# A change to a kernel

A Trainium2 kernel in raw Bass. Each change is traced through the code before it is run; then its result is given, and at the end why.

## The inputs

From the reference program:

~~~python
D_MODEL = 1024
BATCH = 1
SEQ = 256
DEPTH = 1
CHUNK = 64
Q_BLOCK = 128
NORM_EPS = 1e-6
MLA_HEADS = 8
MLA_Q_RANK = 384
MLA_KV_RANK = 256
MLA_NOPE = 64
MLA_ROPE = 32
MLA_QK_DIM = MLA_NOPE + MLA_ROPE
MLA_V = 64
ROPE_THETA = 10000.0
FOX_HEADS = 8
FOX_HEAD_DIM = 64
FOX_WIDTH = FOX_HEADS * FOX_HEAD_DIM
SSM_HEADS = 16
SSM_HEAD_DIM = 64
SSM_INNER = SSM_HEADS * SSM_HEAD_DIM
SSM_GROUPS = 2
SSM_STATE = 128
SSM_CONV = 4
SSM_XBC = SSM_INNER + 2 * SSM_GROUPS * SSM_STATE
D_FF = 2816
FFN_CONV = 3
N_BRANCH = 3
MLA_OUT = MLA_HEADS * MLA_V
MLA_IN = MLA_Q_RANK + MLA_KV_RANK + MLA_ROPE
FOX_IN = 3 * FOX_WIDTH + FOX_HEADS
SSM_IN = SSM_INNER + SSM_XBC + SSM_HEADS
GATE_IN = N_BRANCH * D_MODEL
D_IN = MLA_IN + FOX_IN + SSM_IN + GATE_IN
DEPTH_2 = 2
HEAD_DIM = 64
N_SB_HEADS = 12
SB_WIDTH = N_SB_HEADS * HEAD_DIM
N_MEM_HEADS = 4
MEM_WIDTH = N_MEM_HEADS * HEAD_DIM
MEM_TOKENS = 256
MIX_WIDTH = SB_WIDTH + MEM_WIDTH
POOL_WINDOWS = (2, 4, 8, 16)
SB_BLOCK = 128
def setup_inputs(seed=0):
    out = dict(first_inputs(seed))
    for name, value in second_inputs(seed + 1).items():
        if name != "x":
            out[name + "_2"] = value
    return out
def setup_inputs(seed=0):
    import zlib
    import numpy as np
    out = dict(_drawn_inputs(seed))
    spreads = {}
    factors = {'norm_mix_g': 3.321,
     'b_gate': 8.0,
     'mla_q_norm_g': 8.0,
     'mla_kv_norm_g': 8.0,
     'mla_q_gain': 8.0,
     'mla_k_gain': 8.0,
     'fox_q_gain': 8.0,
     'fox_k_gain': 8.0,
     'ssm_conv_b': 7.439,
     'ssm_D': 45.055,
     'ssm_norm_g': 5.024,
     'norm_ffn_g': 3.937,
     'ffn_conv_b': 8.0,
     'mem_norm_2': 8.0,
     'a_norm_mix_2': 3.907,
     'a_scale_2': 3.93,
     'a_w_mem_kv_2': 2.728,
     'a_norm_ffn_2': 3.438,
     'kv_norm_2': 14.472,
     'b_norm_mix_2': 8.0,
     'b_w_mem_kv_2': 2.925,
     'b_norm_ffn_2': 10.427}
    for name, (base, spread) in spreads.items():
        noise = np.random.default_rng([zlib.crc32(name.encode()), seed]).standard_normal(out[name].shape)
        drawn = base * np.exp(spread * noise) if base else spread * noise
        out[name] = __import__('jax').numpy.asarray(drawn.astype(out[name].dtype))
    for name, factor in factors.items():
        out[name] = (out[name] * factor).astype(out[name].dtype)
    return out
~~~

## The kernel

This version passes the check below. Parts that the changes do not touch are left out, as marked.

~~~python
from collections import Counter
from contextlib import ExitStack
import numpy as np
import concourse.bass as bass
from concourse import mybir
ALU = mybir.AluOpType
ACT = mybir.ActivationFunctionType
AX_X = mybir.AxisListType.X
F32 = mybir.dt.float32
I32 = mybir.dt.int32
F32R = mybir.dt.float32r
P = 128
S = 256
TT = S // P
DM = 1024
KC = DM // P
# ... lines 17 to 28 left out
NFF = FF // P
# ... lines 30 to 38 left out
RING = 4
SLOT = KC * 2 * P
HALF = NFF // 2
# ... lines 42 to 44 left out
def constants():
    at, parts = {}, []
# ... lines 47 to 49 left out
    zero = 0 * one
# ... lines 51 to 92 left out
def parameters(i):
    at, parts = {}, []
# ... lines 95 to 165 left out
    if stage in ("uk", "uv"):
# ... lines 167 to 176 left out
def order():
    def norm(name):
        return [(k, name, i) for i in range(4) for k in ("sq", "ns")] + [("nm", name)]
    def late(name, groups):
        per = len(groups) // 4
        out = []
        for i in range(4):
            out += groups[per * i:per * i + per] + [("sq", name, i)]
            if i:
                out.insert(len(out) - 1 - (per > 1), ("ns", name, i - 1))
# ... lines 187 to 195 stand in the diff
    up = [("g", "uq", n) for n in range(4)] + [("g", "uk", n) for n in range(4)]
    up += [("g", "uv", 0), ("g", "uv", 1)]
    for t, g in enumerate(up):
        st += [g] + ([("sq", f"m{t}")] if t < 8 else []) + ([("nm", f"m{t - 1}")] if 1 <= t <= 8 else [])
        st += [("rope", t - 2)] if t >= 2 else []
# ... lines 201 to 242 left out
STEPS = order()
WIDE = {"x1": 4, "mem": 8, "ssm": 4, "ffn1": 4, "mixa": 4, "ffna": 4, "mixb": 8, "ffnb": 4, "last": 8}
LATE = ("ssm", "ffn1", "mixa", "ffna", "mixb", "ffnb")
# ... lines 246 to 248 left out
def number(steps):
    group, load, last, s_use, t_use, o_use, normed, split = {}, {}, {}, {}, {}, {}, {}, {}
# ... lines 251 to 254 left out
        key = load_key(stage, i)
        keys = [(stage, 2 * i), key] if stage[:4] == "down" else [key]
        for key in keys:
# ... lines 258 to 264 left out
    for s in steps:
# ... lines 266 to 268 left out
            for j in range(NFF):
                one(f"up{s[1]}", j)
        if s[0] in ("rope", "cb", "A") or (s[0] == "nm" and s[1] not in WIDE) or \
                (s[0] == "ns" and s[2] == (3 if s[1] == "ssm" else 0)):
# ... lines 273 to 279 stand in the diff
            o_use[s[1], s[2] // 2] = no
            no += 1
        if s[0] == "nm":
            normed[s[1]] = nn
            nn += NORMS[s[1]][3]
    return group, load, last, s_use, t_use, o_use, normed, split
NORM_AT = {s[1]: n for n, s in enumerate(s for s in STEPS if s[0] == "nm")}
FFN_BASE = {"1": 0, "a": NFF, "b": 2 * NFF}
SMALL = [f"f{n}" for n in range(4)] + [f"m{n}" for n in range(8)]
SOFTMAX = ("fox", "mla", "mema", "memb")
GROUP, LOAD, LAST, S_USE, T_USE, O_USE, NORMED, SPLITS = number(STEPS)
def tanh_uses(steps):
    ends, count = [], 0
    for s in steps:
        if s[0] == "g" and s[1] == "gate" and s[2] < 8:
            ends.append(("brm", s[2]) if s[2] < 4 else ("brf", s[2] - 4))
        elif s[0] == "g" and s[1] in ("xbc", "z"):
            count += 1
            ends.append(count)
    return ends
TANHS = tanh_uses(STEPS)
BY_LOAD = {n: k for k, n in LOAD.items()}
BY_SPLIT = {n: k for k, n in SPLITS.items()}
HALVES = {k: n for n, k in enumerate(k for k in LOAD if k[0][:4] == "down" and k[1] % 2 == 0)}
# ... lines 304 to 313 stand in the diff
GROUP_OF = {}
for _k, _g in GROUP.items():
# ... lines 316 to 321 stand in the diff
            return ctx.enter_context(nc.sbuf_tensor(name, shape, dt))
        def sem(name):
            return ctx.enter_context(nc.semaphore(name))
        ring = sb("ring", [P, RING, SLOT])
        w_hi = sb("w_hi", [P, 2, SLOT], F32R)
        w_lo = sb("w_lo", [P, 2, SLOT], F32R)
        cst = sb("cst", [P, cst_in.shape[1]])
        par = sb("par", [P, par_in.shape[1]])
# ... lines 330 to 337 left out
        fdt = sb("fdt", [P, 4, 48])
# ... lines 339 to 347 left out
        st = sb("st", [P, 2, 8])
        acc = sb("acc", [P, 2, 2 * S])
        sg = sb("sg", [P, 2, 2 * S])
        def zone():
            z = ExitStack()
            return z, lambda name, shape, dt=F32: z.enter_context(nc.sbuf_tensor(name, shape, dt))
# ... lines 354 to 361 left out
        mem = zb("mem", [P, KC, S])
# ... lines 363 to 366 left out
        trig = merged[:, 0:4, :].rearrange("p (a c) t -> p a (c t)", a=2)
# ... lines 368 to 370 left out
        prod = lnv
        xtok = fqk[:, :, :].rearrange("p (t c) s -> p t (c s)", t=2)
        yssm = mqk[:, 0:8, :]
        gates3 = mqk[:, 8:16, :]
# ... lines 375 to 401 left out
        banks = [ctx.enter_context(nc.psum_tensor(f"bank{b}", [P, 512], F32)) for b in range(RING)]
        Sb = [ctx.enter_context(nc.psum_tensor(f"S{b}", [P, 512], F32)) for b in range(2)]
        Tb = ctx.enter_context(nc.psum_tensor("T", [P, 512], F32))
        Ob = ctx.enter_context(nc.psum_tensor("O", [P, 512], F32))
        const_in = sem("const_in")
        x_here = [sem(f"x_here{i}") for i in range(4)]
        mem_here, pos_here = sem("mem_here"), sem("pos_here")
        landed = [sem(f"landed{b}") for b in range(RING)]
        grouped = sem("grouped")
        evacuated = [sem(f"evacuated{b}") for b in range(RING)]
        s_done, t_done, o_done = sem("s_done"), sem("t_done"), sem("o_done")
        s_free = [sem("s_free0"), sem("s_free1")]
        t_free, o_free = sem("t_free"), sem("o_free")
        squared, rstd_ready, normed = sem("squared"), sem("rstd_ready"), sem("normed")
        act_seq, dve_seq = sem("act_seq"), sem("dve_seq")
        stick_done = sem("stick_done")
        weighted = sem("weighted")
        summed = sem("summed")
        angles, trig_ready = sem("angles"), sem("trig_ready")
        f_y, f_e, f_u, f_l, f_ready = sem("f_y"), sem("f_e"), sem("f_u"), sem("f_l"), sem("f_ready")
        small_ready = sem("small_ready")
        half_ready = sem("half_ready")
        roped = sem("roped")
        decay_ready = sem("decay_ready")
        masked, exped, probs = sem("masked"), sem("exped"), sem("probs")
        headed = sem("headed")
# ... lines 428 to 434 stand in the diff
        half_done = sem("half_done")
        sq_read = sem("sq_read")
        t_ready, xh_ready = sem("t_ready"), sem("xh_ready")
        hid_t, hid_high = sem("hid_t"), sem("hid_high")
        cst2_here = sem("cst2_here")
        tapped = sem("tapped")
        stored = sem("stored")
        padded = sem("padded")
        def C(name, a=0, b=None):
            o, n = cst_at[name]
            which = cst
            if o >= cst.shape[1]:
                which, o = cst2, o - cst.shape[1]
            return which[:, o + a:o + (n if b is None else b)]
        def Cp(name, p0, p1, a=0, b=None):
            o, n = cst_at[name]
            return cst[p0:p1, o + a:o + (n if b is None else b)]
# ... lines 452 to 497 left out
        def used(key):
            return (half_done, HALVES[key] + 1) if key in HALVES else (grouped, LAST[key] + 1)
        def sums_bank(name):
            return Tb if name == "ssm" else Sb[S_USE["nm", name] % 2]
# ... lines 502 to 507 stand in the diff
        @block.sync
        def _(sp):
            sp.dma_start(pos[NOPE:QK, :], pos_in).then_inc(pos_here, 16)
            sp.dma_start(par[:, :], par_in).then_inc(const_in, 16)
# ... lines 512 to 516 left out
            def load(key):
                n = LOAD[key]
                src = w["ukv" if key[0] == "ukv" else key[0]][key[1]]
                if n >= RING:
                    before = BY_LOAD[n - RING]
                    sp.wait_ge(*((lo_ready, SPLITS[before] + 1) if before in SPLITS else used(before)))
                sp.dma_start(ring[:, n % RING, 0:src.shape[-1]], src).then_inc(landed[n % RING], 16)
            def ffn_loads(name):
                stage = f"up{name}"
                src, n0, q0 = w[stage], LOAD[stage, 0], SPLITS[stage, 0]
                for j in range(RING):
                    load((stage, j))
                with sp.Fori(1, NFF // RING) as it:
                    for u in range(RING):
                        sp.wait_ge(lo_ready, it * RING + (q0 + u - RING + 1))
                        sp.dma_start(ring[:, (n0 + u) % RING, :],
                                     src[bass.ds(it * RING + u, 1), :, :].rearrange("o p n -> (o p) n"))\
                          .then_inc(landed[(n0 + u) % RING], 16)
                for j in range(NFF // RING * RING, NFF):
                    load((stage, j))
            for s in STEPS:
                if s == ("sq", "mem", 0):
                    sp.dma_start(flat(mem[:, :, :]), mem_in).then_inc(mem_here, 16)
# ... lines 540 to 554 left out
        def _(pe):
# ... lines 556 to 562 left out
            def t_bank(s):
                if T_USE[s] >= 1:
                    pe.wait_ge(t_free, T_USE[s])
                return Tb
            def have(stage, i):
                g = GROUP[stage, i]
                pe.wait_ge(evacuated[g % RING], g // RING + 1)
# ... lines 570 to 573 left out
            def split_parts(key):
                pe.wait_ge(lo_ready, SPLITS[key] + 1)
                q = SPLITS[key] % 2
                return w_hi[:, q, :], w_lo[:, q, :]
            def three(out, w_of, x_of, ks, wait=None, stationary=True, whole=True):
# ... lines 579 to 588 left out
            def feature3(stage, i, wide, parts, first=None, xs=None):
                xs = xs or (xh, xl)
                W = split_parts(load_key(stage, i))
                b = banks[GROUP[stage, i] % RING]
                for m, (c0, width) in enumerate(parts):
                    last = three(b[0:width, m * S:m * S + S],
                                 lambda a, k: W[a][:, k * wide + c0:k * wide + c0 + width],
                                 lambda a, k: xs[a][:, k, :], range(KC), first if m == 0 else None)
                return last
            def token3(stage, i, wide, first=None, xs=None):
                xs = xs or (xh, xl)
                W = split_parts(load_key(stage, i))
                b = banks[GROUP[stage, i] % RING]
                for tt in range(TT):
                    last = three(b[:, tt * wide:(tt + 1) * wide], lambda a, k: W[a][:, k * wide:(k + 1) * wide],
                                 lambda a, k: xs[a][:, k, tt * P:(tt + 1) * P], range(KC),
                                 first if tt == 0 else None, stationary=False)
                return last
# ... lines 607 to 622 left out
            def after(norm):
                if norm == "mixb":
                    return lambda k: (normed, NORMED[norm] + k // 2 * 2 + 1)
                by = 1 if norm in ("mem", "cq", "ckv") else 2
                return lambda k: (normed, NORMED[norm] + k // by + 1)
            two = [(0, P, 0), (P, P, 0)]
            two3 = [(0, P), (P, P)]
            def group(stage, i):
                g = GROUP[stage, i]
                key = load_key(stage, i)
                u = LOAD[key]
                if key not in SPLITS:
                    pe.wait_ge(landed[u % RING], 16 * (u // RING + 1))
                if g >= RING:
# ... lines 637 to 643 stand in the diff
                    last = feature3(stage, i, P + QK, [(0, P), (P, QK)])
# ... lines 645 to 657 stand in the diff
                    o = i % 2 * 2 * QK
                    last = feature_major(stage, i, W, 3, UQ_W // 2, [(o, QK, 0), (o + QK, QK, 0)],
                                         lambda k: cqkv[:, k, :], after("cq") if i == 0 else None)
                elif stage == "uk":
                    last = feature_major(stage, i, W, 2, DM, [(2 * i * P, NOPE, 0), ((2 * i + 1) * P, NOPE, 0)],
                                         lambda k: cqkv[:, 3 + k, :], after("ckv") if i == 0 else None)
                elif stage == "uv":
                    b = banks[g % RING]
                    Wv = W[:, 0:2 * DM].rearrange("p (k h d) -> p k h d", k=2, h=8)
                    for tt in range(TT):
# ... lines 668 to 717 left out
            def ffn(name):
                g0, q0 = GROUP["up" + name, 0], SPLITS["up" + name, 0]
                def up(u, it):
                    g, q = g0 + u, q0 + u
                    pe.wait_ge(lo_ready, it * RING + (q + 1))
                    pe.wait_ge(evacuated[g % RING], it + g // RING)
# ... lines 724 to 752 left out
            def norm_sums(s):
# ... lines 754 to 760 left out
                if name in SMALL:
                    lhs = C("blk") if width == 64 else Cp("ones", 0, QK, 0, QK)
                    half = SMALL.index(name) % 2
# ... lines 764 to 811 left out
            def turn(s):
# ... lines 813 to 831 left out
                    last = nc.tensor.transpose(b[:, j * P:(j + 1) * P], pr[:, r, c * P:(c + 1) * P], C("ident"))
                last.then_inc(t_done, 1)
            def values(s):
# ... lines 835 to 838 left out
                if k in SOFTMAX:
                    pe.wait_ge(t_free, T_USE["C", k, h] + 1)
# ... lines 841 to 851 left out
                if k == "ssd" and h == 0:
                    pe.wait_ge(t_free, T_USE["xt", 3] + 1)
# ... lines 854 to 863 left out
            for s in STEPS:
# ... lines 865 to 884 left out
                elif s[0] == "xt":
                    b = t_bank(s)
                    pe.wait_ge(finished, 6)
                    for j in range(4):
# ... lines 889 to 894 stand in the diff
                    for tt in range(TT):
                        last = nc.tensor.transpose(b[:, tt * P:(tt + 1) * P], rstd[:, tt * P:(tt + 1) * P], C("ident"))
                    last.then_inc(t_done, 1)
# ... lines 898 to 904 left out
        def _(act):
# ... lines 906 to 909 left out
            def own(ins):
                n["seq"] += 1
                ins.then_inc(act_seq, 1)
                act.wait_ge(act_seq, n["seq"])
            def got(stage, i):
                g = GROUP[stage, i]
                act.wait_ge(grouped, g + 1)
                return banks[g % RING], evacuated[g % RING]
            def high(raw, q, wait_landed, wait_used=None):
# ... lines 919 to 927 stand in the diff
            def group(stage, i):
                if stage == "brs":
                    for j in {0: [], 3: [2, 3]}.get(i, [i - 1]):
# ... lines 931 to 942 stand in the diff
                    pair = b[:, :].rearrange("p (a t) -> p a t", a=2)
                    if stage == "min2":
                        kr = b[NOPE:QK, S:2 * S].unsqueeze(1).to_broadcast([ROPE, 8, S])
                        A(cqkv[:, 4, :], b[:, 0:S], ACT.Copy)
                        A(mqk[NOPE:QK, 8:16, :], kr, ACT.Copy).then_inc(free, 1)
                        return
                    if stage == "kv":
                        for tt in range(TT):
                            last = A(v_sb[:, tt, i * S:(i + 1) * S], b[:, tt * S:(tt + 1) * S], ACT.Identity,
                                     bias=C("zero"), scale=rT[:, tt:tt + 1])
                        last.then_inc(free, 1)
# ... lines 954 to 962 left out
                    A(to, pair, ACT.Copy).then_inc(free, 1)
                elif stage in ("xbc", "z", "gate"):
                    b, free = got(stage, i)
                    r = n["fin"] % 2
                    if stage != "gate" or i < 8:
                        if n["fin"] >= 2:
# ... lines 969 to 971 left out
                            else:
                                act.wait_ge(evacuated[GROUP[end] % RING], GROUP[end] // RING + 1)
                        n["fin"] += 1
                    if stage == "xbc":
                        if i == 0:
                            act.wait_ge(half_ready, 1)
                        for m in range(2):
                            c = 2 * i + m
                            last = A(acc[:, r, m * S:(m + 1) * S], b[:, m * S:(m + 1) * S], ACT.Identity,
                                     bias=halves[:, 24 + c:25 + c], scale=half_tap(c, 3))
                        last.then_inc(lin, 1)
                        splits(GROUP[stage, i])
                        act.wait_ge(free, GROUP[stage, i] // RING + 1)
                        A(sg[:, r, :], acc[:, r, :], ACT.Tanh, bias=C("zero")).then_inc(tanhed, 1)
                    elif stage == "z":
                        A(sg[:, r, :], b[:, :], ACT.Tanh, bias=C("zero"), scale=0.5)
                        A(flat(zs[:, 2 * i:2 * i + 2, :]), b[:, :], ACT.Identity, bias=C("zero"), scale=0.5)\
                            .then_inc(free, 1)
                    else:
# ... lines 991 to 994 left out
                        last.then_inc(free, 1)
            def input_ready(name, i):
# ... lines 997 to 1008 left out
                elif name in ("ffna", "mixa", "mixb", "last"):
                    before = {"ffna": "outa", "mixa": "down1", "mixb": "downa", "last": "downb"}[name]
# ... lines 1011 to 1021 left out
            def squares(name, i=None):
# ... lines 1023 to 1031 left out
                if name in SMALL:
# ... lines 1033 to 1037 left out
                    A(sqr[0:p, m % 2 * 2 * S:(m % 2 + 1) * 2 * S].rearrange("p (c t) -> p c t", c=ch), src[:, :, :],
                      ACT.Square, bias=Cp("zero", 0, p)).then_inc(squared, 1)
# ... lines 1040 to 1042 left out
                if i is None:
                    A(sqr[0:p, 0:ch * S].rearrange("p (c t) -> p c t", c=ch), src[:, 0:ch, :], ACT.Square,
                      bias=Cp("zero", 0, p)).then_inc(squared, 1)
                    return
                if i >= 2:
                    act.wait_ge(sq_read, 3 * n["wide"] + i - 1)
                A(sqr[:, i % 2 * 2 * S:(i % 2 + 1) * 2 * S], flat(src[:, 2 * i:2 * i + 2, :]), ACT.Square,
# ... lines 1050 to 1060 stand in the diff
                    act.wait_ge(rstd_ready, NORM_AT[name])
                cols = 2 * S if name in SMALL else S
                A(lnv[0:p, 0:cols], sums_bank(name)[0:p, 0:cols], ACT.Ln, bias=Cp("eps", 0, p),
                  scale=1.0 / width).then_inc(s_free[u % 2], 1)
# ... lines 1065 to 1071 stand in the diff
                    .then_inc(rstd_ready, 1)
                if name == "x1":
                    for i in range(4):
                        act.wait_ge(t_ready, i + 1)
                        A(flat(xh[:, 2 * i:2 * i + 2, :]), sqr[:, i % 2 * 2 * S:(i % 2 + 1) * 2 * S], ACT.Copy)\
                            .then_inc(xh_ready, 1)
            def head_exp(s):
# ... lines 1079 to 1082 left out
                if k == "ssd":
# ... lines 1084 to 1087 left out
                    A(pr[:, r, 0:384], b[:, 0:384], ACT.Exp, bias=C("zero")).then_inc(s_free[u % 2], 1)
                elif k == "sb":
# ... lines 1090 to 1096 left out
                    A(log, log, ACT.Ln, bias=C("one")).then_inc(exped, 1)
                else:
# ... lines 1099 to 1103 left out
                    for j, (a, e) in enumerate(edges):
                        last = A(pr[:, r, a:e], b[:, a:e] if memory else sc[:, r, a:e], ACT.Exp,
                                 bias=st[:, r, j:j + 1], scale=SC64 if memory else 1.0,
                                 accum_out=st[:, r, 2 + j:3 + j])
                    last.then_inc(s_free[u % 2] if memory else exped, 1)
            def head_turn(s):
# ... lines 1110 to 1117 left out
                act.wait_ge(t_done, T_USE[s] + 1)
                cols = 512 if k in ("mema", "memb") else 384
                A(pT[:, r, 0:cols], Tb[:, 0:cols], ACT.Copy).then_inc(t_free, 1)
            def stick_exp(s):
# ... lines 1122 to 1126 left out
                A(pT[:, h % 2, 0:384], pr[:, h % 2, 0:384], ACT.Exp, bias=C("zero")).then_inc(weighted, 1)
            def head_out(s):
# ... lines 1129 to 1133 left out
                A(head_io(k, h)[3], Ob[:, 0:S], ACT.Copy).then_inc(headed, 1)
            def ffn(name):
                conv = name == "1"
                g0, n0, q0 = GROUP["up" + name, 0], LOAD["up" + name, 0], SPLITS["up" + name, 0]
                def up(j, u, it):
                    g = g0 + u
                    bank, free = banks[g % RING], evacuated[g % RING]
                    r = u % 2
                    def parts():
                        if isinstance(j, int) and j + 2 >= NFF:
                            splits(g0 + j)
                            return
# ... lines 1146 to 1153 stand in the diff
                            act.wait_ge(up_hid, it * RING + (u - 1))
                        for m in range(2):
                            o = par_at["ffn_conv"] + 4 * m
# ... lines 1157 to 1163 stand in the diff
                        A(sg[:, r, 0:S], acc[:, r, 0:S], ACT.Silu, bias=C("zero")).then_inc(up_silu, 1)
                for j in range(RING):
                    up(j, j, 0)
                with act.Fori(1, NFF // RING) as it:
                    for u in range(RING):
                        up(it * RING + u, u, it)
# ... lines 1170 to 1173 left out
            A(expA[:, :], par[:, par_at["A_log"]:par_at["A_log"] + 2 * SSM_H], ACT.Exp, bias=C("zero"))\
                .then_inc(small_ready, 1)
            for s in STEPS:
# ... lines 1177 to 1185 left out
                elif s[0] == "sq":
# ... lines 1187 to 1189 left out
                elif s[0] == "xt":
                    i = s[1]
                    act.wait_ge(t_done, T_USE[s] + 1)
                    for c in range(2):
# ... lines 1194 to 1199 stand in the diff
                    act.wait_ge(t_free, T_USE[s] + 1)
                elif s[0] == "B":
                    head_exp(s)
                elif s[0] == "E":
# ... lines 1204 to 1209 left out
        def _(dve):
            n = Counter()
            V = nc.vector
            stt = V.scalar_tensor_tensor
            def own(ins):
                n["seq"] += 1
                ins.then_inc(dve_seq, 1)
                dve.wait_ge(dve_seq, n["seq"])
            def got(stage, i):
                g = GROUP[stage, i]
                dve.wait_ge(grouped, g + 1)
                return banks[g % RING], evacuated[g % RING]
# ... lines 1222 to 1244 stand in the diff
                dve.wait_ge(f_e, 1)
                V.tensor_scalar(u, e, 1.0, None, ALU.add).then_inc(f_u, 1)
                dve.wait_ge(f_l, 1)
                own(stt(u, u, -1.0, e, ALU.add, ALU.subtract))
                own(V.tensor_tensor(l, l, u, ALU.subtract))
                own(stt(y, y, 0.0, l, ALU.max, ALU.add))
                y3 = y.rearrange("p (t c) -> p t c", t=2)
                V.tensor_scalar(logf[:, :, 0:FOX_H], y3[:, :, 0:FOX_H], -1.0, None, ALU.mult)
                dve.wait_ge(small_ready, 1)
                stt(adt[:, :, :], y3[:, :, FOX_H:24], -1.0, expA[:, :].rearrange("p (t h) -> p t h", t=2),
                    ALU.mult, ALU.mult).then_inc(f_ready, 1)
# ... lines 1256 to 1281 left out
            def merged_low(i):
                dve.wait_ge(merged_hi, i + 1)
                V.tensor_tensor(flat(merged_l[:, 2 * i:2 * i + 2, :]), pair(merged, i),
                                flat(merged_h[:, 2 * i:2 * i + 2, :]), ALU.subtract).then_inc(merged_lo, 1)
            def factor(wide, p=P):
                return rstd[0:p, 0:S].unsqueeze(1).to_broadcast([p, 2, wide])
            def group(stage, i):
# ... lines 1289 to 1294 left out
                if stage in ("uq", "uk"):
                    b, free = got(stage, i)
                    p, c = (QK, 2 * i) if stage == "uq" else (NOPE, 8 + 2 * i)
                    V.tensor_copy(mqk[0:p, c:c + 2, :], b[0:p, :].rearrange("p (a t) -> p a t", a=2)).then_inc(free, 1)
                    return
                if stage in ("qma", "qmb", "kk", "qq", "pool"):
                    b, free = got(stage, i)
                    p = POOL_C if stage == "pool" else P
                    whole, c = {"qma": (qma_, 0), "qmb": (qm, 0), "kk": (qk_sb, 6 + 2 * i), "qq": (qk_sb, 2 * i),
                                "pool": (None, 0)}[stage]
                    to = padu[0:POOL_C, 0, :, 16:16 + S] if whole is None else whole[:, c:c + 2, :]
                    if stage == "pool":
                        if i == 0:
                            dve.wait_ge(padded, 1)
                        else:
                            dve.wait_ge(pooled_s, i)
# ... lines 1311 to 1317 stand in the diff
                    n["fin"] += 1
                    dve.wait_ge(lin, i + 1)
                    for tap in (2, 1, 0):
                        late = 3 - tap
                        for m in range(2):
                            part = acc[:, r, m * S + late:(m + 1) * S]
                            ins = stt(part, b[:, m * S:(m + 1) * S - late], half_tap(2 * i + m, tap),
                                      part, ALU.mult, ALU.add)
                            if m == 1 and tap:
                                own(ins)
                    ins.then_inc(free, 1)
                    splits(GROUP[stage, i])
                    dve.wait_ge(tanhed, i + 1)
                    stt(pair(xbc, i), sg[:, r, :], 1.0, acc[:, r, :], ALU.add, ALU.mult).then_inc(finished, 1)
                elif stage == "z":
                    r = n["fin"] % 2
                    n["fin"] += 1
                    copied(stage, i)
                    stt(pair(zs, i), sg[:, r, :], 1.0, pair(zs, i), ALU.add, ALU.mult).then_inc(finished, 1)
                elif stage == "gate":
# ... lines 1338 to 1345 stand in the diff
                            dve.wait_ge(roped, 8)
                        stt(pair(merged, i), gate, 1.0, b[:, :], ALU.add, ALU.mult).then_inc(free, 1)
# ... lines 1348 to 1358 stand in the diff
                            ins.then_inc(merged_s, 1)
                            if i == 3:
                                merged_low(3)
                                splits(GROUP[stage, i])
                        else:
                            own(ins)
                elif stage == "outa" or stage[:4] == "down":
                    b, free = got(stage, i)
                    V.tensor_tensor(x[:, i, :], x[:, i, :], b[:, 0:S], ALU.add).then_inc(free, 1)
                elif stage in ("out1", "outb"):
                    b, free = got(stage, i)
                    stt(pair(x, i), b[:, :], 0.5 if stage == "out1" else 1.0, pair(x, i), ALU.mult, ALU.add)\
                        .then_inc(free, 1)
# ... lines 1372 to 1387 left out
                elif stage == "wg":
                    b, free = got(stage, i)
# ... lines 1390 to 1393 left out
                    last.then_inc(free, 1)
            def low_parts(name, i):
                if name not in LATE:
                    return
                for gain, hi, lo in split_to(name):
                    n["xl"] += 1
                    dve.wait_ge(xh_ready, 4 + n["xl"])
                    for c in (2 * i, 2 * i + 1):
# ... lines 1402 to 1409 stand in the diff
                ch, p, _, ops = NORMS[name]
                if ops == 1:
                    stt(flat(src), flat(src), Pm(gain, 0, 0, p), rstd[0:p, :], ALU.mult, ALU.mult)\
                        .then_inc(normed, 1)
                    return
                if name in LATE:
                    return
                if name == "x1":
                    def rest(i):
                        dve.wait_ge(xh_ready, i + 1)
                        V.tensor_tensor(pair(xl, i), sqr[:, i % 2 * 2 * S:(i % 2 + 1) * 2 * S], pair(xh, i),
                                        ALU.subtract).then_inc(normed, 1)
# ... lines 1422 to 1435 left out
            def head_probs(s):
# ... lines 1437 to 1459 left out
                else:
                    dve.wait_ge(s_done, u + 1)
                    if k in ("mema", "memb"):
                        own(V.tensor_reduce(st[:, r, 0:2], b[:, :].rearrange("p (a t) -> p a t", a=2), AX_X, ALU.max,
                                            negate=True))
                        V.tensor_scalar(st[:, r, 0:2], st[:, r, 0:2], SC64, None, ALU.mult).then_inc(masked, 1)
                        dve.wait_ge(s_free[u % 2], u // 2 + 1)
                        edges = [(0, S), (S, 2 * S)]
                    else:
                        stt(sc[:, r, 0:384], b[:, 0:384], SC64 if k == "fox" else SC_MLA,
                            C("m_fox" if k == "fox" else "m_mla"), ALU.mult, ALU.add).then_inc(s_free[u % 2], 1)
# ... lines 1471 to 1490 left out
            def head_out(s):
# ... lines 1492 to 1497 left out
                stt(yssm[:, c, :], xbc[:, c, :], Pm("ssm_D", c), Ob[:, 0:S], ALU.mult, ALU.add).then_inc(headed, 1)
                dve.wait_ge(headed, O_USE[k, c] + 1)
                V.tensor_tensor(yssm[:, c, :], yssm[:, c, :], zs[:, c, :], ALU.mult).then_inc(summed, 1)
            def ffn(name):
                conv = name == "1"
                g0, n0, q0 = GROUP["up" + name, 0], LOAD["up" + name, 0], SPLITS["up" + name, 0]
                base = FFN_BASE[name]
                def up(j, u, it):
                    g = g0 + u
                    bank, free = banks[g % RING], evacuated[g % RING]
                    r = u % 2
                    def parts():
# ... lines 1510 to 1520 stand in the diff
                            late = 2 - tap
                            for m in range(2):
                                o = par_at["ffn_conv"] + 4 * m + tap
                                part = acc[:, r, m * S + late:(m + 1) * S]
                                ins = stt(part, y[:, m * S:(m + 1) * S - late], par[:, bass.ds(j * 8 + o, 1)],
                                          part, ALU.mult, ALU.add)
# ... lines 1527 to 1535 stand in the diff
                    dve.wait_ge(hid_t, it * RING + (base + u + 1))
                    hi, lo = hid_parts(j)
                    V.tensor_copy(hi, h).then_inc(hid_high, 1)
                    dve.wait_ge(hid_high, it * RING + (base + u + 1))
                    V.tensor_tensor(lo, h, hi, ALU.subtract).then_inc(up_hid, 1)
                with dve.Fori(0, NFF // RING) as it:
                    for u in range(RING):
                        up(it * RING + u, u, it)
# ... lines 1544 to 1546 left out
            for o, name, wide in ((0, "b_gate", 24), (24, "ssm_conv_b", N_XBC), (24 + N_XBC, "ssm_conv_w", 4 * N_XBC)):
                last = V.tensor_scalar(halves[:, o:o + wide], par[:, par_at[name]:par_at[name] + wide], 0.5, None,
                                       ALU.mult)
            last.then_inc(half_ready, 1)
            for s in STEPS:
                if s[0] == "g":
# ... lines 1553 to 1558 stand in the diff
                    low_parts(*s[1:])
                    if s[1:] == ("mixa", 3):
                        V.memset(padu[:, :, :, 0:16], 0.0).then_inc(padded, 1)
                elif s[0] == "nm":
                    norm_apply(s)
                elif s[0] == "rope":
# ... lines 1565 to 1576 left out
                    V.tensor_tensor(part, part, tg[rows, 0, :], ALU.add).then_inc(roped, 1)
# ... lines 1578 to 1589 left out
        def _(pool):
# ... lines 1591 to 1607 left out
            def up(j, u, it):
# ... lines 1609 to 1611 left out
                pool.wait_ge(up_silu, it * RING + (u + 1))
                Q.tensor_tensor(h, sg[:, r, 0:S], acc[:, r, S:2 * S], ALU.mult).then_inc(hid_t, 1)
                pool.wait_ge(hid_t, it * RING + (u + 1))
                Q.tensor_copy(hi, h).then_inc(hid_high, 1)
                pool.wait_ge(hid_high, it * RING + (u + 1))
                Q.tensor_tensor(lo, h, hi, ALU.subtract).then_inc(up_hid, 1)
# ... lines 1618 to 1626 left out
def kernel(**inputs):
# ... lines 1628 to 1633 left out
    par_at, par = parameters(i)
# ... lines 1635 to 1646 left out
    got = r.results[0]["out_0"]
    return got.reshape(P, KC, S).transpose(2, 1, 0).reshape(1, S, DM)
~~~

## The check

Each version is built for the chip and then run in the instruction-level simulator with its race detector on. The run must end, and the outputs must be finite and agree with the reference within bounds. A version can fail by a data race, a semaphore race, a deadlock, NaN or inf, wrong values, a read of memory that it has not written, or a refusal by the build. The simulator fills memory that was never written with NaN and refuses most reads of bytes that still belong to an earlier tile.

## Change 1, to the kernel above

~~~diff
--- before.py
+++ after.py
@@ -187,9 +187,9 @@
         return out
     def down(n):
         return [("g", f"down{n}", c) for c in range(KC)]
-    st = [("trig",)] + norm("x1") + [("g", "fdt", 0)]
-    st += [("g", "min", 0)] + norm("mem") + [("g", "min", 1), ("g", "min2", 0)]
-    st += [("g", "memkv", n) for n in range(4)]
+    st = norm("x1") + [("g", "fdt", 0)]
+    st += [("g", "min", 0), ("ft",)] + norm("mem") + [("g", "min", 1), ("g", "min2", 0)]
+    st += [("g", "memkv", 0), ("trig",)] + [("g", "memkv", n) for n in range(1, 4)]
     st += [("sq", "cq"), ("g", "fqk", 0), ("nm", "cq"), ("sq", "ckv"), ("g", "fqk", 1), ("nm", "ckv")]
     st += [("sq", "f0"), ("g", "fqk", 2), ("nm", "f0"), ("sq", "f1"), ("g", "fqk", 3), ("nm", "f1")]
     st += [("sq", "f2"), ("g", "fv", 0), ("nm", "f2"), ("sq", "f3"), ("g", "fv", 1), ("nm", "f3")]
@@ -273,7 +273,7 @@
             key = ("nm", s[1]) if s[0] == "ns" else s
             s_use[key] = ns
             ns += 1
-        if s[0] in ("xt", "rt") or (s[0] == "C" and s[1] in SOFTMAX):
+        if s[0] in ("xt", "rt", "ft") or (s[0] == "C" and s[1] in SOFTMAX):
             t_use[s] = nt
             nt += 1
         if s[0] == "D" and s[2] % 2 == 0:
@@ -304,10 +304,10 @@
 def split_before():
     at = {}
     for n, key in BY_SPLIT.items():
-        g = LAST[BY_SPLIT[n - 2]] if n >= 2 else 0
+        g = LAST[BY_SPLIT[n - 2]] if n >= 2 else -1
         before = BY_LOAD.get(LOAD[key] - RING)
         if before is not None and before not in SPLITS:
-            g = max(g, LAST[before])
+            g = max(g, min(LAST[before] + 2, GROUP_OF[key] - 1))
         assert g <= GROUP_OF[key]
         at.setdefault(g, []).append(key)
     return at
@@ -316,6 +316,14 @@
     for _key in ([(_k[0], 2 * _k[1])] if _k[0][:4] == "down" else []) + [load_key(*_k)]:
         GROUP_OF.setdefault(_key, _g)
 SPLIT_AT = split_before()
+LAST_PAIR = {max(GROUP[t[1:]] for t in STEPS[n - 2:n] if t[0] == "g"): s[1] for n, s in enumerate(STEPS)
+             if s[0] == "sq" and s[1] in LATE and s[1] != "ssm" and s[2] == 3}
+def split_at(g, behind=None):
+    late = [key for key in SPLIT_AT.get(g, []) if LAST[BY_SPLIT[SPLITS[key] - 2]] == g
+            and BY_SPLIT[SPLITS[key] - 2] not in HALVES] if g in LAST_PAIR else []
+    if behind:
+        return late
+    return [key for key in SPLIT_AT.get(g, []) if key not in late]
 def build(nc, cst_at, par_at, x_in, mem_in, pos_in, cst_in, cst2_in, par_in, w, out):
     with ExitStack() as ctx:
         def sb(name, shape, dt=F32):
@@ -428,7 +436,6 @@
         lin, tanhed, finished = sem("lin"), sem("tanhed"), sem("finished")
         merged_s = sem("merged_s")
         merged_hi, merged_lo = sem("merged_hi"), sem("merged_lo")
-        rt_ready = sem("rt_ready")
         pooled_s = sem("pooled_s")
         up_lin, up_silu, up_hid = sem("up_lin"), sem("up_silu"), sem("up_hid")
         hi_ready, lo_ready = sem("hi_ready"), sem("lo_ready")
@@ -502,6 +509,8 @@
         def stick_parts(h):
             both = (sc, G)[h % 2]
             return both[:, 0, 0:384], both[:, 1, 0:384]
+        def halves_of(wide):
+            return (0, wide // 2), (wide // 2, wide)
         def hid_parts(j):
             return (t[:, bass.ds(j, 1), :].rearrange("p o t -> p (o t)") for t in (hid_hi, hid_lo))
         block = ctx.enter_context(nc.Block())
@@ -637,7 +646,7 @@
                     pe.wait_ge(evacuated[g % RING], g // RING)
                 W = ring[:, u % RING, :]
                 if stage == "fdt":
-                    last = token3(stage, i, 24, after("x1"))
+                    last = feature3(stage, i, 24, [(0, 24)], after("x1"))
                 elif stage in ("min", "fqk", "xbc", "z", "gate"):
                     last = feature3(stage, i, 256, two3)
                 elif stage == "min2":
@@ -645,13 +654,15 @@
                 elif stage == "fv":
                     last = token3(stage, i, 256)
                 elif stage[:4] == "down":
+                    base = FFN_BASE[stage[4]]
+                    hidden = lambda k: (up_hid, base + k + 1)
                     for half in range(2):
-                        pe.wait_ge(up_hid, FFN_BASE[stage[4]] + (half + 1) * HALF)
                         parts = split_parts((stage, 2 * i + half))
                         last = three(banks[g % RING][:, 0:S],
                                      lambda a, k: parts[a][:, (k % HALF) * P:(k % HALF + 1) * P],
                                      lambda a, k: (hid_hi, hid_lo)[a][:, k, :],
-                                     range(half * HALF, (half + 1) * HALF), whole=half == 1)
+                                     range(half * HALF, (half + 1) * HALF),
+                                     hidden if i == 0 else None, whole=half == 1)
                         if half == 0:
                             last.then_inc(half_done, 1)
                 elif stage == "uq":
@@ -889,6 +900,13 @@
                         last = nc.tensor.transpose(b[:, j * P:(j + 1) * P],
                                                    xbc[:, 2 * s[1] + j // 2, (j % 2) * P:(j % 2 + 1) * P], C("ident"))
                     last.then_inc(t_done, 1)
+                elif s[0] == "ft":
+                    b = t_bank(s)
+                    have("fdt", 0)
+                    for tt in range(TT):
+                        last = nc.tensor.transpose(b[:, tt * 24:(tt + 1) * 24], acc[0:24, 0, tt * P:(tt + 1) * P],
+                                                   Cp("ident", 0, 24, 0, 24))
+                    last.then_inc(t_done, 1)
                 elif s[0] == "rt":
                     b = t_bank(s)
                     pe.wait_ge(rstd_ready, NORM_AT["mixb"] + 1)
@@ -919,9 +937,10 @@
                 act.wait_ge(*wait_landed)
                 if wait_used is not None:
                     act.wait_ge(*wait_used)
-                A(w_hi[:, q % 2, 0:raw.shape[-1]], raw, ACT.Copy).then_inc(hi_ready, 1)
-            def splits(g):
-                for key in SPLIT_AT.get(g, []):
+                for a, e in halves_of(raw.shape[-1]):
+                    A(w_hi[:, q % 2, a:e], raw[:, a:e], ACT.Copy).then_inc(hi_ready, 1)
+            def splits(g, behind=None):
+                for key in split_at(g, behind):
                     u, q = LOAD[key], SPLITS[key]
                     high(ring[:, u % RING, 0:w[key[0]].shape[-1]], q, (landed[u % RING], 16 * (u // RING + 1)),
                          used(BY_SPLIT[q - 2]) if q >= 2 else None)
@@ -931,12 +950,6 @@
                         merged_high(j)
                 if stage != "xbc":
                     splits(GROUP[stage, i])
-                if stage == "fdt":
-                    act.wait_ge(f_y, 1)
-                    A(fdt[:, 1, :], fdt[:, 1, :], ACT.Exp, bias=C("zero"), scale=-1.0).then_inc(f_e, 1)
-                    act.wait_ge(f_u, 1)
-                    A(fdt[:, 3, :], fdt[:, 2, :], ACT.Ln, bias=C("zero")).then_inc(f_l, 1)
-                    return
                 copies = {"min", "min2", "fqk", "fv", "uv", "memkv", "kv"}
                 if stage in copies:
                     b, free = got(stage, i)
@@ -1050,11 +1063,16 @@
                   bias=C("zero")).then_inc(squared, 1)
                 if i == 3:
                     n["wide"] += 1
+                    for g, norm in LAST_PAIR.items():
+                        if norm == name:
+                            splits(g, behind=True)
             def norm_rstd(s):
                 name = s[1]
+                if name == "x1":
+                    splits(-1)
                 ch, p, width, _ = NORMS[name]
                 u = S_USE[s]
-                if name in LATE or name == "last":
+                if name in LATE or name in ("last", "x1"):
                     nc.scalar.preload_act_table_set("natural_log")
                 act.wait_ge(s_done, u + 1)
                 if NORM_AT[name]:
@@ -1065,7 +1083,7 @@
                 if n["normed"]:
                     act.wait_ge(normed, n["normed"])
                 n["normed"] += NORMS[name][3]
-                if name in LATE or name == "last":
+                if name in LATE or name in ("last", "x1"):
                     exp_and_ln()
                 act.wait_ge(s_free[u % 2], u // 2 + 1)
                 A(rstd[0:p, 0:cols], lnv[0:p, 0:cols], ACT.Exp, bias=Cp("zero", 0, p), scale=-0.5)\
@@ -1146,8 +1164,7 @@
                         l = n0 + u + 2
                         high(ring[:, l % RING, :], q0 + u + 2, (landed[l % RING], it * 16 + 16 * (l // RING + 1)),
                              (grouped, it * RING + (g + 1)))
-                    if not conv:
-                        parts()
+                    parts()
                     act.wait_ge(free, it + (g // RING + 1))
                     if conv:
                         if not (isinstance(j, int) and j < 2):
@@ -1157,7 +1174,6 @@
                             last = A(acc[:, r, m * S:(m + 1) * S], pr[:, r, m * S:(m + 1) * S], ACT.Identity,
                                      bias=par[:, bass.ds(j * 8 + o + 3, 1)], scale=par[:, bass.ds(j * 8 + o + 2, 1)])
                         last.then_inc(up_lin, 1)
-                        parts()
                         act.wait_ge(tapped, it * 2 * RING + (2 * u + 2))
                         A(sg[:, r, 0:S], acc[:, r, 0:S], ACT.Silu, bias=C("zero")).then_inc(up_silu, 1)
                     else:
@@ -1194,6 +1210,11 @@
                         last = A(xtok[:, :, (2 * i + c) * P:(2 * i + c + 1) * P],
                                  Tb[:, c * 2 * P:(c + 1) * 2 * P].rearrange("p (t f) -> p t f", t=2), ACT.Copy)
                     last.then_inc(t_free, 1)
+                elif s[0] == "ft":
+                    act.wait_ge(f_y, 1)
+                    A(fdt[:, 1, :], fdt[:, 1, :], ACT.Exp, bias=C("zero"), scale=-1.0).then_inc(f_e, 1)
+                    act.wait_ge(f_u, 1)
+                    A(fdt[:, 3, :], fdt[:, 2, :], ACT.Ln, bias=C("zero")).then_inc(f_l, 1)
                 elif s[0] == "rt":
                     act.wait_ge(t_done, T_USE[s] + 1)
                     A(rT[:, :], Tb[:, 0:2 * P:P], ACT.Copy).then_inc(t_free, 1)
@@ -1222,23 +1243,24 @@
             def copied(stage, i):
                 g = GROUP[stage, i]
                 dve.wait_ge(evacuated[g % RING], g // RING + 1)
-            def low(raw, q, count):
-                dve.wait_ge(hi_ready, count)
-                wide = raw.shape[-1]
-                V.tensor_tensor(w_lo[:, q % 2, 0:wide], raw, w_hi[:, q % 2, 0:wide], ALU.subtract)\
-                    .then_inc(lo_ready, 1)
-            def splits(g):
-                for key in SPLIT_AT.get(g, []):
+            def low(raw, q, it, count):
+                for m, (a, e) in enumerate(halves_of(raw.shape[-1])):
+                    dve.wait_ge(hi_ready, it * 2 * RING + (2 * count - 1 + m))
+                    last = V.tensor_tensor(w_lo[:, q % 2, a:e], raw[:, a:e], w_hi[:, q % 2, a:e], ALU.subtract)
+                last.then_inc(lo_ready, 1)
+            def splits(g, behind=None):
+                for key in split_at(g, behind):
                     u, q = LOAD[key], SPLITS[key]
-                    low(ring[:, u % RING, 0:w[key[0]].shape[-1]], q, q + 1)
+                    low(ring[:, u % RING, 0:w[key[0]].shape[-1]], q, 0, q + 1)
             def pair(ap, i):
                 return flat(ap[:, 2 * i:2 * i + 2, :])
             def softplus():
-                b, free = got("fdt", 0)
+                use = T_USE["ft",] + 1
+                dve.wait_ge(t_done, use)
                 y, e, u, l = (fdt[:, j, :] for j in range(4))
                 o = par_at["fdt_bias"]
-                V.tensor_tensor(y, b[:, 0:48], par[:, o:o + 48], ALU.add).then_inc(free, 1)
-                copied("fdt", 0)
+                V.tensor_tensor(y, Tb[:, 0:48], par[:, o:o + 48], ALU.add).then_inc(t_free, 1)
+                dve.wait_ge(t_free, use)
                 yf_ = y.rearrange("p (t c) -> p t c", t=2)[:, :, 0:FOX_H]
                 own(V.tensor_scalar(yf_, yf_, -1.0, None, ALU.mult))
                 stt(e, y, -1.0, y, ALU.mult, ALU.max).then_inc(f_y, 1)
@@ -1311,7 +1333,8 @@
                     V.tensor_tensor(to, b[0:p, :].rearrange("p (a t) -> p a t", a=2),
                                     factor(S, p), ALU.mult).then_inc(free, 1)
                 if stage == "fdt":
-                    softplus()
+                    b, free = got("fdt", 0)
+                    V.tensor_copy(acc[0:24, 0, 0:S], b[0:24, 0:S]).then_inc(free, 1)
                 elif stage == "xbc":
                     b, free = got(stage, i)
                     r = n["fin"] % 2
@@ -1338,8 +1361,11 @@
                     if i < 8:
                         n["fin"] += 1
                 elif stage in ("brm", "brf", "brs"):
+                    copied("gate", {"brm": 0, "brf": 4, "brs": 8}[stage] + i)
+                    if stage == "brs":
+                        g3 = gates3[:, 2 * i:2 * i + 2, :]
+                        own(stt(g3, g3, 1.0, factor(S), ALU.add, ALU.mult))
                     b, free = got(stage, i)
-                    copied("gate", {"brm": 0, "brf": 4, "brs": 8}[stage] + i)
                     gate = pair(gates3, i) if stage == "brs" else sg[:, (n["fin"] - 1) % 2, :]
                     if stage == "brf":
                         if i == 0:
@@ -1348,11 +1374,9 @@
                     else:
                         if stage == "brs" and i:
                             dve.wait_ge(merged_s, i)
-                        stt(prod[:, :], gate, 1.0, b[:, :], ALU.add, ALU.mult).then_inc(free, 1)
+                        stt(prod[:, :], gate, 0.0 if stage == "brs" else 1.0, b[:, :], ALU.add, ALU.mult)\
+                            .then_inc(free, 1)
                     copied(stage, i)
-                    if stage == "brs":
-                        p3 = prod[:, :].rearrange("p (a t) -> p a t", a=2)
-                        own(V.tensor_tensor(p3, p3, factor(S), ALU.mult))
                     if stage != "brf":
                         ins = V.tensor_tensor(pair(merged, i), pair(merged, i), prod[:, :], ALU.add)
                         if stage == "brs":
@@ -1402,8 +1426,14 @@
                         last = stt(lo[:, c, :], norm_io(name)[0][:, c, :], Pm(gain, c), hi[:, c, :],
                                    ALU.mult, ALU.subtract)
                     last.then_inc(normed, 1)
+                if i == 3:
+                    for g, norm in LAST_PAIR.items():
+                        if norm == name:
+                            splits(g, behind=True)
             def norm_apply(s):
                 name = s[1]
+                if name == "x1":
+                    splits(-1)
                 n["norms"] += 1
                 dve.wait_ge(rstd_ready, n["norms"])
                 src, to, gain = norm_io(name)
@@ -1510,11 +1540,12 @@
                         if isinstance(j, int) and j + 2 >= NFF:
                             splits(g0 + j)
                         else:
-                            low(ring[:, (n0 + u + 2) % RING, :], q0 + u + 2, it * RING + (q0 + u + 3))
+                            low(ring[:, (n0 + u + 2) % RING, :], q0 + u + 2, it, q0 + u + 3)
                     dve.wait_ge(grouped, it * RING + (g + 1))
                     y = (pr if conv else acc)[:, r, :]
                     V.tensor_tensor(y.rearrange("p (a t) -> p a t", a=2), bank[:, :].rearrange("p (a t) -> p a t", a=2),
                                     factor(S), ALU.mult).then_inc(free, 1)
+                    parts()
                     if conv:
                         dve.wait_ge(up_lin, it * RING + (u + 1))
                         for tap in (1, 0):
@@ -1527,9 +1558,7 @@
                             ins.then_inc(tapped, 1)
                             if tap:
                                 dve.wait_ge(tapped, it * 2 * RING + (2 * u + 1))
-                        parts()
                         return
-                    parts()
                     h = sg[:, r, S:2 * S]
                     dve.wait_ge(up_silu, it * RING + (base + u + 1))
                     V.tensor_tensor(h, sg[:, r, 0:S], acc[:, r, S:2 * S], ALU.mult).then_inc(hid_t, 1)
@@ -1553,6 +1582,8 @@
                     group(*s[1:])
                 elif s[0] == "trig":
                     angles_()
+                elif s[0] == "ft":
+                    softplus()
                 elif s[0] == "ffn":
                     ffn(s[1])
                 elif s[0] == "sq" and len(s) == 3:
~~~

### Trace

1. Hunks in order.
   - `order()`: `("trig",)` moves behind `memkv` 0, and a step `("ft",)` follows `min` 0.
   - `number`: `ft` takes a T-bank use.
   - `split_before`: the first two splits go to key -1; splits that follow an unsplit load are delayed.
   - `LAST_PAIR`/`split_at`: some splits move behind the last `sq` of a late norm.
   - `rt_ready` is removed; `halves_of` is new.
   - PE: `fdt` becomes feature-major, `down` waits per k, `ft` transposes into `Tb`.
   - ACT: `high` works in two halves; softplus Exp/Ln move to `ft`; x1 preloads tables; the ffn `parts()` call moves.
   - DVE: `low` in halves; `softplus` reads `Tb`; `fdt` is copied to `acc`; `brs` scales `gates3`; `parts()` moves.

2. Layout of `fdt`. `feature3(stage, i, 24, [(0, 24)], after("x1"))` writes `b[0:24, 0:256]` from `W[a][:, k*24:k*24+24]`, the same k-major weight slices `token3` used. DVE copies to `acc[0:24, 0, 0:S]`. PE transposes `acc[0:24, 0, tt*P:(tt+1)*P]`, a [24,128] operand, with a [24,24] identity into `b[:, tt*24:(tt+1)*24]`, [128,24]. The two results fill `Tb[:, 0:48]` as (t, c), the layout that `par[:, o:o+48]` and `y.rearrange("p (t c) -> p t c", t=2)` expect. Values agree.

3. Is `acc` written before PE reads it? `have("fdt", 0)` waits on `evacuated[0] >= 1`, and the increment sits on that `tensor_copy`. Is it overwritten too soon? The printed next writer is ACT at `xbc`, whose `got` waits for a PE group issued after the transposes; the Trainium skill (TensorE) says matmuls complete in program order. Closed. DVE reading PSUM and writing SBUF is legal, and the identity is on the same partitions 0 to 23. `Cp` reads only `cst`, so "ident" must be in the first constant tensor; that layout is left out.

4. T bank counts. `T_USE["ft",]` is the first T use, 0, so `t_bank` waits for nothing. PE's `t_done` becomes 1, softplus waits `t_done >= 1`, and its add carries `t_free` to 1, which it then waits for. Every later use is shifted by one through `T_USE`, and `t_bank` waits `t_free >= T_USE[s]`. ACT's increments therefore follow DVE's first one. Printed waits use `T_USE[...] + 1`, with no constants to correct. No ambiguous count.

5. Cycle around `ft`? PE: `fdt`, `min` 0, `ft`. `fdt` needs split 0 and `min` 0 split 1, both at key -1. ACT does them at the head of `norm_rstd("x1")`, before waiting on `s_done`; with q < 2 it passes `None` for the use wait. DVE does the low parts at the head of `norm_apply("x1")`, before `rstd_ready`. At `ft`, ACT waits `f_y` from DVE, DVE waits `t_done` from PE, and PE waits DVE's earlier copy. No edge returns. `f_e`, `f_u`, `f_l` keep their alternation, and `expA` is signalled before the step loop.

6. Halved splits. Split q raises `hi_ready` to 2q+1 and 2q+2. `low(..., 0, q + 1)` waits 2(q+1)-1+m, the same pair. In the loop, count is q0+u+3 for split q0+u+2: at it=0, u=0 the waits are 2q0+5 and 2q0+6; at it=4 they rise by 4·8=32, matching 16 more splits at two each. Width 192 for `fdt` gives 0..96 and 96..192; SLOT 2048 gives 1024 each. Only the last half raises `lo_ready`; both are on DVE, which the Trainium skill calls strict FIFO, so the earlier half has been written when the later one completes. `lo_ready` still counts one per split, so PE and SP waits hold.

7. Delayed splits. `min(LAST[before] + 2, GROUP_OF[key] - 1)` never goes past the key's use, and is at least `LAST[before]` since the new key is used later. Could split order invert? In a run of unsplit loads followed by splits, both terms rise with n: S3 is capped at `GROUP_OF[S3] - 1`, and S4 sits at `LAST[S2]`, not earlier in a contiguous run. An inversion would need irregular interleaving (U S U U S S); most of `order()` is left out, so this cannot be fully closed. The printed early part moves from split keys to memkv, back to split keys and then to uq/uk/uv, each as a block.

8. `LAST_PAIR`. For four groups, the two steps before `sq` 3 are the last group and `ns` 2; for eight, `ns` 2 and the last group, as `insert(len(out) - 1 - (per > 1), ...)` gives. So g is the last group. `splits(g)` skips the late keys on both engines, and `behind=True` runs them after `squares` 3 on ACT and `low_parts` 3 on DVE. Could a key at the same g run ahead of a lower q? Two keys share g through a down pair: the one whose q-2 is a first half is not late and has the lower q. Order is kept. ACT's wait there is on group g, already issued; DVE waits only on ACT. Closed.

9. `down`. `hidden(k)` is `(up_hid, base + k + 1)`, with absolute k from 0..HALF-1 and then HALF..NFF-1. At i=0 the last is base+22, the old final bound. Each `up_hid` sits on the `lo` write, which waited on `hid_high` for `hi`. For i ≥ 1 PE has passed those waits. If `three` applies `wait` per k as with `after`, nothing is read early; its body is left out, but `after` hands it the same form.

10. ffn `parts()`. ACT now splits before waiting on `free`; its wait is `grouped >= it*4+g+1`, which PE gives without this split. DVE evacuates the bank first, raising `free`, then waits for `hi_ready`. ACT's high part comes before its `free` wait, so neither blocks the other. w slot q0+u+2 reuses q0+u's slot only after group g ended. Then `up_lin` and `tapped` proceed as before. Closed.

11. `brs`. `copied("gate", 8 + i)` precedes the write to `gates3`, so ACT's values have landed. `own` completes (g+1)·r before `stt(prod, gate, 0.0, b, add, mult)` reads it: the same product. `factor(S)` is [P,2,S] and `g3` [P,2,S]. `rstd` was already read in this DVE step; the read moves only ahead of `got`, within the same step. `prod` is still guarded by `merged_s`, and `copied(stage, i)` orders its read. For `brm` only the order of two waits changes.

12. `trig` moves later, still before every `rope`. `trig` aliases `merged[:, 0:4, :]`, first written by printed code in the much later branches. The scratch of `angles_` is left out. `rt_ready` has no printed use remaining; the printed `rt` code signals through `t_free`.

13. No printed line yields a failure. The riskiest new access is PE's read of `acc` and DVE's read of `Tb` at `ft`, closed by `have("fdt", 0)` and `dve.wait_ge(t_done, use)`. Residual risk lies in unseen lines: scratch for angles, the placement of `ident`, and interleaved split order. The forecast is a pass.

Verdict before the run: it passes the check (chance of passing: 77 in 100).

### Result

The version passed the check.

## Why change 1 passed

A near version deadlocked:

~~~text
DeadlockException: Deadlock detected!
simulate(): machine quiescent with 76 timeline(s) still parked — deadlock:
  core 0 I-11586: parked on SemWait { wait: SyncWait { sync_type: semaphore, id: 137, ant_name: Some("f_ready"), wait_mode: sem_ge_imm, wait_value: Some(1), wait_reg: None }, receive_overhead_ns: 35 }
  core 0 I-517: parked on SemWait { wait: SyncWait { sync_type: semaphore, id: 125, ant_name: Some("normed"), wait_mode: sem_ge_imm, wait_value: Some(1), wait_reg: None }, receive_overhead_ns: 29 }
[cut]
~~~

From that version to this one:

~~~diff
--- before.py
+++ after.py
@@ -305,5 +305,5 @@
     at = {}
     for n, key in BY_SPLIT.items():
-        g = LAST[BY_SPLIT[n - 2]] if n >= 2 else 0
+        g = LAST[BY_SPLIT[n - 2]] if n >= 2 else -1
         before = BY_LOAD.get(LOAD[key] - RING)
         if before is not None and before not in SPLITS:
@@ -1070,5 +1070,5 @@
                 name = s[1]
                 if name == "x1":
-                    splits(0)
+                    splits(-1)
                 ch, p, width, _ = NORMS[name]
                 u = S_USE[s]
@@ -1434,5 +1434,5 @@
                 name = s[1]
                 if name == "x1":
-                    splits(0)
+                    splits(-1)
                 n["norms"] += 1
                 dve.wait_ge(rstd_ready, n["norms"])
~~~

The easiest place to break was the split work done early at `x1`. `high` and `low` may run there for the first two splits only, because a later split waits for a group that PE cannot finish before `x1` is normed. `used(BY_SPLIT[q - 2]) if q >= 2 else None` gives splits 0 and 1 no wait on a group. Split 2 must wait for the user of split 0, which is `fdt`, group 0, so `LAST[BY_SPLIT[0]]` is 0 and split 2 has key 0.

The `-1` in `else -1` keeps splits 0 and 1 apart from it, and `splits(-1)` then runs only those two. Split 2 runs at the `fdt` step through `splits(GROUP[stage, i])`, after ACT has issued the `x1` Exp.

In the near version all three shared key 0. `splits(0)` in `norm_rstd` made ACT wait for `grouped >= 1` before raising `rstd_ready`. PE's `fdt` waits for `normed` through `after("x1")`, and `normed` needs `rstd_ready`: a cycle. I-517, parked on `normed` at 1, is likely that PE wait. I-11586, on `f_ready` at 1, is likely downstream, since softplus follows `fdt`. No line shown is ACT's wait on `grouped`; if it was reported, it is in the cut part. The rule, that a split reusing a slot waits for the slot's last group, or for `half_done` where the slot held the first half of a `down` group, comes from the code.

The trace in hindsight. The forecast was right. Step 5 decided it: both first splits at key -1, no use wait for q < 2, and the work placed before `s_done`. It did not place split 2, whose key 0 is what the near version mixed in. Step 6 rests on an inference: strict FIFO is a queue order, from which the trace infers that the later half's completion proves the earlier half's write; the race detector's silence does not settle that on the chip. The pass settles, for this build in the simulator, the doubts in steps 3, 7, 9 and 12 that rested on left-out lines: where `ident` lies, the split order, the body of `three`, and the scratch of `angles_`.

To carry over. When a prologue runs work filed under a group's key, list every item with that key and check that none waits for the group which the prologue itself enables.
